# A change to a kernel

A Trainium2 kernel in raw Bass. Each change is traced through the code before it is run; then its result is given, and at the end why.

## The inputs

From the reference program:

~~~python
D_MODEL = 1024
BATCH = 1
SEQ = 256
DEPTH = 2
DEC_BATCH = 8
DEC_SEQ = 4
PAST_LEN = 1024
PAGE_SIZE = 128
N_EVEN = (DEPTH + 1) // 2
N_ODD = DEPTH // 2
H_A = 8
D_A = 64
Q_BLOCK = 128
MIX_A = H_A * D_A
H_B = 4
DK_B = 128
DV_B = 128
CONV_W = 4
DELTA_CHUNK = 64
CONV_DIM = H_B * (2 * DK_B + DV_B)
MIX_B = H_B * DV_B
MIX_EVEN = MIX_A + MIX_B
EVEN_WIDTHS = (MIX_A, MIX_A, MIX_A, H_A, CONV_DIM, H_B, H_B, MIX_B)
EVEN_PROJ = MIX_A * 3 + H_A + CONV_DIM + 2 * H_B + MIX_B
D_C = 2 * D_MODEL
H_C = 8
GD_C = D_C // H_C
CHUNK_C = 128
N_GROUPS = 4
EXPERTS_PER_GROUP = 8
N_EXPERTS = N_GROUPS * EXPERTS_PER_GROUP
TOP_K_INNER = 2
D_EXPERT = 256
EPS = 1e-6
kernel_name = 'fox_deltanet_gmlp_hmoe_step'
~~~

The reference program's inputs, by name, type and shape:

~~~text
x_prompt: float32 [1, 256, 1024]
x_sample: float32 [8, 4, 1024]
cache_k: float32 [1, 80, 128, 8, 64]
cache_v: float32 [1, 80, 128, 8, 64]
cache_logf: float32 [1, 80, 128, 8]
state_delta: float32 [1, 8, 4, 128, 128]
state_conv: float32 [1, 8, 3, 1536]
page_table: int32 [8, 8]
norm_mix: float32 [2, 1024]
norm_ffn: float32 [2, 1024]
norm_final: float32 [1024]
w_in_even: float32 [1, 1024, 3600]
w_out_even: float32 [1, 1024, 1024]
fox_forget_bias: float32 [1, 8]
dn_conv_w: float32 [1, 4, 1536]
dn_a_log: float32 [1, 4]
dn_dt_bias: float32 [1, 4]
dn_norm_w: float32 [1, 128]
w_in_odd: float32 [1, 1024, 4096]
gm_ln_w: float32 [1, 2048]
gm_ln_b: float32 [1, 2048]
gm_spatial_w: float32 [1, 8, 128, 128]
gm_spatial_b: float32 [1, 8, 128]
w_out_odd: float32 [1, 2048, 1024]
moe_router_group: float32 [2, 1024, 4]
moe_router_expert: float32 [2, 1024, 32]
moe_w_gate: float32 [2, 32, 1024, 256]
moe_w_up: float32 [2, 32, 1024, 256]
moe_w_down: float32 [2, 32, 256, 1024]
~~~

## The kernel

This version passes the check below. Parts that the changes do not touch are left out, as marked.

~~~python
from contextlib import ExitStack
import concourse.bass as bass
from concourse import mybir
F32 = mybir.dt.float32
I32 = mybir.dt.int32
ALU = mybir.AluOpType
ACT = mybir.ActivationFunctionType
AX = mybir.AxisListType
P = 128
D = 1024
KD = D // P
TP, NB, QS = 256, 8, 4
TS = NB * QS
T = TP + TS
TOK = [(0, 128), (128, 128), (256, TS)]
EPS = 1e-6
HA, DA = 8, 64
NPAIR = HA // 2
NPAGE, PG = 8, 128
HB, DB = 4, 128
# ... lines 21 to 65 left out
def build(nc, t):
    ctx = ExitStack()
    with ctx:
# ... lines 69 to 74 left out
        ps = ctx.enter_context(nc.psum_tensor("ps", [P, 8, 512], F32))
# ... lines 76 to 86 left out
        lvl = sb("lvl", [P, 7, P])
# ... lines 88 to 107 left out
        ut, one = cum[:, 0:P], cum[:, P:2 * P]
        same, utS, negTS, negQS = (msk[:, i, :] for i in range(4))
# ... lines 110 to 118 left out
        gg = col(262, 12).rearrange("p (t h) -> p t h", t=3)
# ... lines 120 to 142 left out
        qkT = wk(0, 8, T)
# ... lines 144 to 146 left out
        A = 10692
# ... lines 148 to 166 left out
        ktok = htok[:, :, 0:512]
        vtok = htok[:, :, 512:1024]
        mixT = hT
# ... lines 170 to 172 left out
        dMT = wk(A + 1536, 3, HB, P)
# ... lines 174 to 179 left out
        dLT = wk(A + 4608, 3, HB, P)
# ... lines 181 to 187 left out
        vb, wkT, wv = vdt, dT, dLT
# ... lines 189 to 221 left out
        lvf = lvl[:, :, :].rearrange("p a b -> p (a b)")
# ... lines 223 to 247 left out
        def bc(ap, shape):
            return ap.to_broadcast(shape)
# ... lines 250 to 323 left out
        def inv_tiles(l):
            return (0, 1, 2) if l < 2 else (0, 1)
# ... lines 326 to 328 left out
            m = TOK[i][1]
            if i < 2:
                return ps[:, 2 * w + i, :].rearrange("p (h c) -> p h c", h=HB)
            return ps[0:m, 6 + (w > 0), (w == 2) * P:(w == 2) * P + HB * m].rearrange("p (h c) -> p h c", h=HB)
        def kk_ps(i, w):
# ... lines 334 to 347 stand in the diff
        block = ctx.enter_context(nc.Block())
        @block.sync
        def _(sp):
            for i, (r0, n) in enumerate(TOK):
                src = t["x_prompt"][0, r0:r0 + n, :] if i < 2 else t["x_sample"].rearrange("b q d -> (b q) d")
                sp.dma_start(x[0:n, i, :], src).then_inc(s.x_loaded, 16)
# ... lines 354 to 362 left out
            for dst, src in small:
                sp.dma_start(dst, src).then_inc(s.small_loaded, 16)
            def load(sl, src):
                sp.dma_start(ring[:, sl, :].rearrange("p (a b) -> p a b", a=src.shape[1]) if len(src.shape) == 3
                             else ring[:, sl, :], src).then_inc(s_w[sl], 16)
            def even_used(u):
                if u < 14:
                    sp.wait_ge(s.proj_ps, 2 * (u + 1))
                elif u < 17:
# ... lines 372 to 374 left out
            def odd_used(j):
                if j < 8:
                    sp.wait_ge(s.gm_v_ps, v_no("s0" if j < 4 else "s1"))
                elif j < 16:
                    sp.wait_ge(s.gm_u_ps, u_no("s0" if j < 12 else "s1" if j < 14 else (3, 1)))
                elif j < 23:
# ... lines 381 to 386 left out
            def moe_load(layer, r, u, which=None):
# ... lines 388 to 390 left out
                w = m[layer, e:e + 1] if which is None else m[layer, bass.ds(which, 1)]
# ... lines 392 to 448 left out
            for dst, src in rest:
                sp.dma_start(dst, src).then_inc(s.rest_loaded, 16)
# ... lines 451 to 456 left out
            def page_no(t, bl):
                n = (4 * (t // NPAGE) + bl) * NPAGE + t % NPAGE
                return sp.value_load(ptab[0:1, n:n + 1], min_val=0, max_val=ck.shape[0] - 1)
            def k_batch(t):
# ... lines 461 to 463 left out
                elif t == 3:
                    sp.wait_ge(s.dl_ss_ps, 1)
                elif t > 3:
                    sp.wait_ge(s.kt_ps, 4 * (t - 4) + 4)
                for bl in range(4):
                    page = pages[t, bl] if (t, bl) in pages else page_no(t, bl)
                    sp.dma_start(kbuf[t % 4][bl:P:4].rearrange("p j c -> p (j c)"), ck[bass.ds(page, 1)]
                                 .rearrange("a (p j) h d -> (a p) (j h d)", j=4)).then_inc(s_k[t % 4], 16)
            for t_ in range(2 * NPAGE):
                if t_ == 4:
                    for t1 in range(4, 16):
                        for bl in range(4):
                            pages[t1, bl] = page_no(t1, bl)
# ... lines 477 to 480 left out
            sp.wait_ge(s.sa_o, 6)
            sp.wait_ge(s.pa_o, HA)
# ... lines 483 to 519 left out
            for j, i in enumerate(ROWS_FIRST):
                r0, m = TOK[i]
                sp.wait_ge(s.h_ready, rows_no(4) + j + 1)
                dst = t["y_prompt"][0, r0:r0 + m, :] if i < 2 else t["y_sample"].rearrange("b q d -> (b q) d")
                sp.dma_start(dst, htok[0:m, i, :]).then_inc(s.out_misc, 16)
# ... lines 525 to 623 left out
        def _(pe):
# ... lines 625 to 647 left out
            def out_proj(j, c):
# ... lines 649 to 651 left out
                for i in range(2):
                    for hf in range(2):
                        mm(ps[:, 2 * i + hf, :], mixT[:, 2 * j + c, P * i:P * (i + 1)],
                           w[:, c, 512 * hf:512 * (hf + 1)],
                           start=(j == 0 and c == 0), stop=False)
                if c == 1:
                    for e in range(2):
                        for qr in range(4):
                            last = mm(ps[TS * qr:TS * (qr + 1), 4, 0:QC], mixT[:, 2 * j + e, TP:T],
# ... lines 661 to 663 left out
            def out_last(lhs, w, c0, stop_sem):
                for e in range(2):
                    for qr in range(4):
                        last = mm(ps[TS * qr:TS * (qr + 1), 4, 0:QC], lhs[:, c0 + e, TP:T],
# ... lines 668 to 697 left out
            def norm_sums(bank, src, heads, done):
                for j in range(heads):
                    g, e = j % QE, j // QE
                    last = mm(ps[EC * g:EC * (g + 1), bank, 0:T], osel[:, 1 - e:EC + 1 - e], src[:, j, :],
                              start=e == 0, stop=j + QE >= heads)
                last.then_inc(done, 1)
            def norm_row(j):
                return bc(ident[:, EC * (j % QE) + j // QE:EC * (j % QE) + j // QE + 1], [P, P])
            def to_rows(src, i, bank):
                r0, m = TOK[i]
                for c in range(4):
                    last = tr(ps[0:m, bank, P * c:P * (c + 1)], src[:, c, r0:r0 + m], ident[:, :])
                last.then_inc(s.kv_ps, 1)
            for c in range(28):
# ... lines 712 to 729 left out
                if c >= 25:
# ... lines 731 to 740 left out
                    to_rows(qkT[:, 4:8], c - 25, 4)
# ... lines 742 to 752 left out
            def past_sums(grp):
                if grp == 0:
                    pe.wait_ge(s.ks_done, 1)
                for half in range(2):
                    for before in range(2):
                        for g in range(4):
                            pg = 4 * half + g
                            o = ps[32 * g:32 * (g + 1), 7 - grp, P * half:P * (half + 1)].rearrange("p (j a) -> p j a", j=4)
                            if before == 0:
                                last = mm(o, lfp[:, grp, pg, :], ut.rearrange("p (a j) -> p j a", j=4), start=True,
                                          stop=pg == 0)
                            elif pg:
                                last = mm(o, acc[:, grp, 32 * (pg - 1):32 * pg], one.rearrange("p (j a) -> p j a", j=4),
                                          start=False, stop=True)
                last.then_inc(s.first_ps, 1)
            def pa_scores(h):
# ... lines 769 to 773 left out
                mm(b[:, 0:P], maskA[:, h, 0:P], ut, start=True, stop=False, skip_group_check=True)
                mm(b[:, P:P + TP], bc(nlf[:, 0, h:h + 1], [P, P]), cum[:, 0:TP], start=False, stop=False,
                   skip_group_check=True)
                mm(b[:, 2 * P:P + TP], maskA[:, h, P:2 * P], ut, start=False, stop=False, skip_group_check=True)
                for qb, c0, nk in ((0, 0, P), (1, P, TP)):
                    last = mm(b[:, c0:c0 + nk], qkT[o:o + 64, pr, P * qb:P * (qb + 1)], qkT[o:o + 64, 4 + pr, 0:nk],
                              start=False, stop=True, skip_group_check=True)
# ... lines 781 to 788 left out
            def pa_out(h):
# ... lines 790 to 796 left out
                mm(b[:, 0:TP], vtok[:, 0, P * pr:P * (pr + 1)], pPT[:, h % 2, 0:TP], start=True, stop=False,
                   skip_group_check=True)
                mm(b[:, P:TP], vtok[:, 1, P * pr:P * (pr + 1)], pPT[:, h % 2, TP:384], start=False, stop=True,
                   skip_group_check=True).then_inc(s.pa_o_ps, 1)
            for h in range(HA + 2):
                if h < HA:
# ... lines 803 to 814 stand in the diff
                t = n // 4
# ... lines 816 to 837 stand in the diff
                    pe.wait_ge(s.sa_exp, 3)
                for w in range(2):
                    mm(ps[:, w, :], rep_q[0:TS, :], cbias[0:TS, grp, 512 * w:512 * (w + 1)], start=True, stop=False,
                       skip_group_check=True)
                o = ps[:, 2, 0:TS]
                mm(o, rep_q[0:TS, :], bc(cbias[0:TS, grp, 1023:1024], [TS, TS]), start=True, stop=False,
                   skip_group_check=True)
                mm(o, lfn[0:TS, :], utS, start=False, stop=False, skip_group_check=True)
# ... lines 846 to 868 stand in the diff
                    last = mm(decay_cols(i, 1), one if i < 2 else same, gg[0:m, i, :], start=True, stop=True)
                last.then_inc(s.dl_cols_ps, 1)
            def key_products(i):
                r0, m = TOK[i]
                for w in range(2):
                    for h in range(HB):
                        last = mm(kk_ps(i, w)[:, h, :], cv[:, 4 + h, r0:r0 + m],
                                  cv[:, (4 if w == 0 else 0) + h, r0:r0 + m], start=True, stop=True)
                last.then_inc(s.dl_kk_ps, 1)
            def k_scores_own(grp):
# ... lines 879 to 886 stand in the diff
                        pe.wait_ge(s.sa_exp, 3 * grp + j // 4 + 1)
                    if j == 8:
                        last = tr(ps[0:TS, 7, 0:P], sS[:, 1024:1056], ident[:, :])
                    else:
                        last = tr(ps[:, 5 + j // 4, P * (j % 4):P * (j % 4 + 1)], sS[:, P * j:P * (j + 1)], ident[:, :])
                if 8 in js:
                    last.then_inc(s.sa_pt_ps, 1)
            def values(grp):
                for qd in range(2):
                    pe.wait_ge(s_v[qd], 256 * (grp + 1))
                    for j in range(4):
                        for bl in range(4):
                            mm(ps[32 * bl:32 * bl + 32, 7, :], sPT[:, 4 * qd + j, 32 * bl:32 * bl + 32],
                               vquad[:, qd, bl, j], start=qd == 0 and j == 0, stop=False, skip_group_check=True)\
                                .then_inc(s.vpage_free, 1)
                for bl in range(4):
                    last = mm(ps[32 * bl:32 * bl + 32, 7, :], sPT[0:TS, 8, 32 * bl:32 * bl + 32], vtok[0:TS, 2, :],
                              start=False, stop=True, skip_group_check=True)
                last.then_inc(s.sa_o_ps, 1)
            def outputs_turned(grp):
                pe.wait_ge(s.sa_o, 3 * grp + 1)
                for c in range(NPAIR):
                    last = tr(ps[:, 5, P * c:P * (c + 1)], sO[:, P * c:P * (c + 1)], ident[:, :])
                last.then_inc(s.sa_o_ps, 1)
            pe.wait_ge(s.dl_qk, 8)
            for grp in range(2):
# ... lines 913 to 945 stand in the diff
                    pe.wait_ge(s.dl_eR, 3)
                    pe.wait_ge(s.dl_dt, 12)
                    key_products(0)
                    outputs_turned(1)
                    delta_rows(4)
# ... lines 951 to 961 stand in the diff
                    u = inv_ps(i, 0)
                    m = TOK[i][1]
                    for h in range(HB):
# ... lines 965 to 970 stand in the diff
                    for h in range(HB):
                        if 0 < l < 6:
                            mm(inv_ps(i, 1)[:, h, :], dTT[0:m, i, h, 0:m], dU[0:m, i, h, 0:m], start=True, stop=True)
                    for h in range(HB):
# ... lines 975 to 1007 left out
            def o_prompt(h):
# ... lines 1009 to 1011 left out
                for i in range(2):
                    mm(b[:, P * i:P * (i + 1)], wv[:, i, h, :], dQK[:, i, h, :], start=(i == 0), stop=False,
                       skip_group_check=True)
                mm(b[:, P:TP], Sp[:, 0, h, :], cv[:, h, P:TP], start=False, stop=False, skip_group_check=True)
            def o_sample(h):
                o, hs = ps[:, 6 + h % 2, TP:T], slice(TS * h, TS * (h + 1))
                mm(o, q4[hs, :], ident[hs, hs], start=False, stop=False, skip_group_check=True)
                mm(o, v4[hs, :], dq4[hs, :], start=False, stop=True, skip_group_check=True).then_inc(s.dl_o_ps, 1)
# ... lines 1020 to 1060 left out
            out_last(mixT, cview(17), 6, s.gm_o_ps)
            def moe(layer, n):
# ... lines 1063 to 1079 left out
                mm(rk, one[0:1, :], bc(esr[0:1, :].rearrange("p (o e) -> p o e", o=1), [1, 3, NE]), start=True, stop=False,
                   skip_group_check=True)
                spin(0, 14)
                pe.wait_ge(s.rt_oh, layer + 1)
                mm(rk[:, 0:2, :], ut, ohs[:, 0:2, :], start=False, stop=False, skip_group_check=True)
                mm(rk[:, 2, :], ut[0:TS, :], ohs[0:TS, 2, :], start=False, stop=False, skip_group_check=True)
                mm(rk[:, 1:3, :], one, bc(ohs[:, 0:1, :], [P, 2, NE]), start=False, stop=False, skip_group_check=True)
                mm(rk[:, 2, :], one, ohs[:, 1, :], start=False, stop=True, skip_group_check=True).then_inc(s.rank_ps, 1)
# ... lines 1088 to 1399 left out
            def out_rows(j):
# ... lines 1401 to 1410 left out
                for e in range(2):
                    for qr in range(4):
                        last = mm(ps[TS * qr:TS * (qr + 1), 4, 0:QC], uT[:, 2 * j + e, TP:T],
# ... lines 1414 to 1426 left out
        def _(act):
# ... lines 1428 to 1436 left out
            def hT_odd(n_, k):
                act.wait_ge(s.hT_ps, KD * n_ + k + 1)
                if n_ % 2:
                    A_(hT[:, k, :], ps[:, x_bank(k), 0:T], ACT.Copy).then_inc(s.hT_act, 1)
                else:
                    A_(hT[:, k, :], ps[:, k, 0:T], ACT.Copy, scale=nw[:, n_, k:k + 1]).then_inc(s.hT_act, 1)
            def scale_rows(n_, i):
                m = TOK[i][1]
                act.wait_ge(s.rr_done, rms_no(n_) + 1)
                A_(htok[0:m, i, :].rearrange("t (k p) -> t p k", k=KD), x[0:m, i, :].rearrange("t (p k) -> t p k", k=KD),
                   ACT.Copy, scale=rr[0:m, 3 * n_ + i:3 * n_ + i + 1]).then_inc(s.h_ready, 1)
# ... lines 1448 to 1479 left out
            def silu_conv(c):
                act.wait_ge(s.conv_raw, c + 1)
                A_(cv[:, c, 0:TP], craw[:, c, 0:TP], ACT.Silu)
                A_(cv[:, c, TP:T].rearrange("p (b w) -> p b w", b=NB),
                   craw[:, c, XS:XS + NB * 7].rearrange("p (b w) -> p b w", b=NB)[:, :, 0:4],
                   ACT.Silu).then_inc(s.conv_done, 1)
            for c in range(28):
                act.wait_ge(s.proj_ps, c + 1)
                b = ps[:, c % 4, :]
                if c < 12:
                    A_(xc[:, c, 3:XS], b[:, 0:TP], ACT.Copy)
                    A_(xc[:, c, XS:XC].rearrange("p (b w) -> p b w", b=NB)[:, :, 3:7],
                       b[:, TP:T].rearrange("p (b w) -> p b w", b=NB), ACT.Copy).then_inc(s.proj_done, 1)
                elif c < 16:
                    A_(gT[:, c - 12, :], b[:, 0:T], ACT.Silu).then_inc(s.proj_done, 1)
                elif c < 24:
                    A_(qkT[:, c - 16, :], b[:, 0:T], ACT.Copy, scale=DA ** -0.5 if c < 20 else 1.0)\
                        .then_inc(s.proj_done, 1)
                else:
                    A_(vT[:, c - 24, :], b[:, 0:T], ACT.Copy).then_inc(s.proj_done, 1)
# ... lines 1500 to 1505 left out
                if c == 14:
                    act.wait_ge(s.proj_done, NCT)
                    A_(cs27[:, :, 0:24].rearrange("p c (b w) -> p c b w", b=NB),
                       xc[:, :, XS:XC].rearrange("p c (b w) -> p c b w", b=NB)[:, :, :, 4:7], ACT.Copy)\
                        .then_inc(s.cs27, 1)
                    A_(cs27[:, :, 24:27], xc[:, :, TP:TP + 3], ACT.Copy).then_inc(s.cs27, 1)
# ... lines 1512 to 1517 left out
            def store_rows(i):
                r0, m = TOK[i]
                for nm, src in (("k", ktok), ("v", vtok)):
                    if i < 2:
                        dst = t[nm + "_prompt"][0, 0, r0:r0 + m].rearrange("l h d -> l (h d)")
                    else:
                        dst = t[nm + "_sample"][0].rearrange("b l h d -> (b l) (h d)")
                    act.dma_start(dst, src[0:m, i, :]).then_inc(s.out_misc, 16)
                dst = t["logf_prompt"][0, 0, r0:r0 + m] if i < 2 else t["logf_sample"][0].rearrange("b l h -> (b l) h")
                act.dma_start(dst, lf[0:m, i, :]).then_inc(s.out_misc, 16)
            act.wait_ge(s.kv_ps, 5)
            A_(vtok[:, 1, :], ps[:, 1, :], ACT.Copy).then_inc(s.kv_copied, 1)
            ch(A_(fz1[:, 0:1], epsb, ACT.Exp))
            for h in range(HA):
# ... lines 1532 to 1534 left out
                for qb, c0, nk in ((0, 0, P), (1, P, TP)):
                    j = 2 * h + qb
                    act.wait_ge(s.pa_max, 2 * h + 2)
                    A_(pP[:, h % 2, c0:c0 + nk], b[:, c0:c0 + nk], ACT.Exp, bias=pmax[:, j:j + 1],
                       accum_out=psm[:, j:j + 1]).then_inc(s.pa_exp, 1)
                act.wait_ge(s.pa_pt_ps, h + 1)
                A_(pPT[:, h % 2, :], ps[:, 2 + h % 2, 0:384], ACT.Copy).then_inc(s.pa_pt, 1)
# ... lines 1542 to 1549 stand in the diff
                                  .rearrange("p w j a -> p (w j) a"),
                                  ps[32 * g:32 * (g + 1), 7 - grp, 0:2 * P].rearrange("p (w j a) -> p (w j) a", w=2, j=4), ACT.Copy)
                    last.then_inc(s.ks_done, 1)
            act.wait_ge(s.cst_done, 1)
            act.dma_start(t["conv_sample"][0].rearrange("b w c -> (b w) c"), cst[0:24, :]).then_inc(s.out_misc, 16)
            act.dma_start(t["conv_prompt"][0, 0], cst[24:27, :]).then_inc(s.out_misc, 16)
            def k_tile(m):
                act.wait_ge(s.kt_ps, m + 1)
                if m == 4:
                    act.wait_ge(s.out_misc, 16 * 11)
                if m >= 8 and m % 4 == 0:
                    act.wait_ge(s.kpage_free, m // 4 - 1)
                A_(kpT[m // 4 % 2][:, m % 4].rearrange("p c (b a) -> p c a b", b=4),
                   ps[:, kt_bank(m), :].rearrange("p (c a b) -> p c a b", c=NPAIR, b=4), ACT.Copy).then_inc(s.kt_act, 1)
            for grp in range(2):
                for m in range(36 * grp, 32 * grp + 32, 2):
                    k_tile(m)
                act.wait_ge(s.sa_max, grp + 1)
                for q in range(2):
                    A_(sS[:, 512 * q:512 * (q + 1)].rearrange("p (j a g) -> p j g a", j=4, g=4),
                       ps[:, q, :].rearrange("p (j g a) -> p j g a", j=4, g=4), ACT.Exp, bias=pmax[:, 16 + grp:17 + grp],
# ... lines 1571 to 1583 stand in the diff
                src = ps[:, i, :].rearrange("p (h c) -> p h c", h=HB)[:, :, 0:m]
                A_(eR[:, i, :, 0:m], src, ACT.Exp).then_inc(s.dl_eR, 1)
            act.wait_ge(s.dl_cols, 1)
            ch(A_(egc, gcc, ACT.Exp))
            A_(kdc, kdc, ACT.Exp).then_inc(s.dl_cols, 1)
            for i in range(3):
# ... lines 1590 to 1595 stand in the diff
                for h in range(HB):
                    A_(kbe[0:m, i, h, :], kdt[0:m, i, h, :], ACT.Copy, scale=bex[0:m, i, h:h + 1])
                    A_(vb[0:m, i, h, :], vb[0:m, i, h, :], ACT.Copy, scale=beta[0:m, i, h:h + 1])
            act.wait_ge(s.dl_cols, 2)
            for i in range(3):
                m = TOK[i][1]
                for h in range(HB):
                    last = A_(kdt[:, i, h, :] if i < 2 else k4[TS * h:TS * (h + 1), :], kdt[0:m, i, h, :], ACT.Copy,
                              scale=kdc[0:m, i, h:h + 1])
            last.then_inc(s.dl_scaled, 1)
            for i in range(3):
                act.wait_ge(s.dl_w_ps, i + 1)
                src = ps[:, 2 * i + 1, :].rearrange("p (h c) -> p h c", h=HB)
                if i < 2:
                    A_(wkT[:, i], src, ACT.Copy).then_inc(s.dl_w, 1)
                else:
                    act.wait_ge(s.pool_chain, consts_made + 3)
                    A_(wqd[:, :, 0, :, 0:QS], src[:, :, 0:TS].rearrange("p h (b q) -> p h b q", q=QS), ACT.Copy).then_inc(s.dl_w, 1)
            act.wait_ge(s.dl_s_ps, 2)
            A_(q4, ps[:, 4, 0:P], ACT.Copy).then_inc(s.dl_w, 1)
            for h in range(HB):
                act.wait_ge(s.dl_o_ps, h + 1)
                A_(oT[:, h, :], ps[:, 6 + h % 2, 0:T], ACT.Copy).then_inc(s.dl_o, 1)
# ... lines 1619 to 1626 left out
            def moe(layer, n_):
                norm_stats(n_)
                act.wait_ge(s.rl_ps, 2 * layer + 1)
                A_(lgT[0:36, :], ps[0:36, 4, 0:T], ACT.Copy).then_inc(s.rl_sb, 1)
# ... lines 1631 to 1637 left out
                def round_(r, part, ask=None):
# ... lines 1639 to 1641 left out
                    def rows_in(q):
                        for k in range(1, KD, 2):
                            W(s.g_ps, KD * NQ, KD * q + k + 1)
                            w = P + EC if first and q == X_TURN else P
                            A_(xgT[q % 2][:, k, 0:w], ps[:, row_bank(k), 0:w], ACT.Copy, scale=nw[:, n_, k:k + 1])\
                                .then_inc(s.xga, 1)
                    def turn(q):
# ... lines 1649 to 1656 left out
                        A_(avT[:, q % 2], ps[:, 2, 0:FT * P].rearrange("p (f c) -> p f c", f=FT), ACT.Copy)\
# ... lines 1658 to 1664 left out
                        A_(ysb[:, 0:512], ps[:, 3, :], ACT.Copy).then_inc(s.y_ev, 1)
                        if first and q == 0:
                            for a in (0, 2):
                                act.wait_ge(s.spb_ps, 4 * layer + a + 1)
                                A_(spb[:, a, :], ps[:, (5, 6, 7, 2)[a], 0:T], ACT.Copy).then_inc(s.spb_act, 1)
                        if first and q == X_TURN - 1:
                            act.wait_ge(s.hot_ps, 4 * layer + 1)
                            A_(hot_pT, ps[:, 7, 0:T], ACT.Copy).then_inc(s.hot_act, 1)
                        if first and q == X_TURN:
                            act.wait_ge(s.hot_ps, 4 * layer + 3)
                            A_(hot_y, ps[:, 7, 0:QC], ACT.Copy).then_inc(s.hot_act, 1)
# ... lines 1676 to 1713 left out
            def gelu(ev, dst, sums):
                if ev in ("s0", "s1"):
                    for qr in range(4):
                        un = 4 * (ev == "s1") + qr
                        acc_ = {"accum_out": lsum[0:TS, 16 + un:17 + un]} if sums else {}
                        last = A_(dst[0:TS, 2, QC * un:QC * (un + 1)], ps[TS * qr:TS * (qr + 1), 4, 0:QC], ACT.Gelu,
                                  scale=rr[0:TS, 8:9], **acc_)
                else:
                    n, i = ev
                    acc_ = {"accum_out": lsum[:, 8 * i + n:8 * i + n + 1]} if sums else {}
                    last = A_(dst[:, i, 512 * n:512 * (n + 1)], ps[:, (2 * n + i) % 4, :], ACT.Gelu,
# ... lines 1725 to 1744 left out
            for c in range(NU):
                h, e = c // 2, c % 2
                act.wait_ge(s.gm_t_ps, c + 1)
                A_(uT[:, c, :], ps[:, 7 if e == 0 else 5 + h % 2, 0:T], ACT.Copy).then_inc(s.gm_t, 1)
# ... lines 1749 to 1751 left out
        def _(dve):
# ... lines 1753 to 1809 left out
            ch(V.tensor_tensor(fz3, fz3, bc(biasrow.rearrange("p (o c) -> p o c", o=1), [P, 3, 16]), ALU.add))
            ch(V.tensor_scalar(fb, fz, -1.0, None, ALU.mult))
            V.tensor_tensor(fa, fz, fb, ALU.max).then_inc(s.fz_copied, 1)
            def gates():
# ... lines 1814 to 1817 left out
                ch(V.scalar_tensor_tensor(gg, fz3[:, :, 8:12], 0.0, fb3[:, :, 8:12], ALU.max, ALU.add))
                ch(V.scalar_tensor_tensor(gg, gg, -1.0, bc(expa.rearrange("p (o c) -> p o c", o=1), [P, 3, 4]),
# ... lines 1820 to 1822 left out
                V.tensor_copy(lfn[0:TS, :].rearrange("p (b h q) -> p b h q", b=4, h=HA),
                              bc(nlf[0:TS, 2, :].rearrange("p (b h q) -> p b h q", b=1, q=1), [TS, 4, HA, QS]))\
                    .then_inc(s.cw_done, 1)
            dve.wait_ge(s.cw_done, 2)
            W_ = XC - 3
            for c in range(NCT):
# ... lines 1829 to 1831 left out
                for w in range(CW):
                    sc = cwc[:, w * NCT + c:w * NCT + c + 1]
                    src = xc[:, c, w:w + W_]
                    if w == 0:
                        ch(V.tensor_scalar(craw[:, c, 0:W_], src, sc, None, ALU.mult))
                    elif w < CW - 1:
                        ch(V.scalar_tensor_tensor(craw[:, c, 0:W_], src, sc, craw[:, c, 0:W_], ALU.mult, ALU.add))
                    else:
                        V.scalar_tensor_tensor(craw[:, c, 0:W_], src, sc, craw[:, c, 0:W_], ALU.mult, ALU.add)\
# ... lines 1841 to 1843 left out
            for b in range(NB):
                for c in range(NPAIR):
                    for e in range(2):
                        o = 8 * c + 4 * e
                        last = V.tensor_copy(qz[64 * e:64 * e + 64, NPAIR * b + c, o:o + QS],
                                             qkT[64 * e:64 * e + 64, c, TP + QS * b:TP + QS * (b + 1)])
            ch(last)
            for h in range(HA):
# ... lines 1852 to 1859 left out
            for pg in range(NPAGE):
                dst, src = acc[:, :, 32 * pg:32 * pg + 32], lfp[:, :, pg, :]
                if pg == 0:
                    last = V.tensor_copy(dst, src)
                else:
                    last = V.tensor_tensor(dst, src, acc[:, :, 32 * pg - 32:32 * pg], ALU.add)
                ch(last)
            V.tensor_copy(rep_q[0:TS, :].rearrange("p (b q) -> p b q", q=QS),
                          bc(ident[0:TS, 0:TS].rearrange("p (b q) -> p b q", q=1), [TS, TS, QS])).then_inc(s.ks_done, 1)
            def rows_copied(n, dst, i, bank):
                m = TOK[i][1]
                dve.wait_ge(s.kv_ps, n)
                V.tensor_copy(dst[0:m, i, :], ps[0:m, bank, :]).then_inc(s.kv_copied, 1)
            for j in range(8):
# ... lines 1874 to 1876 left out
                if j in (2, 5, 7):
                    rows_copied(j // 3 + 1, ktok, j // 3, 4)
            rows_copied(4, vtok, 0, 0)
            rows_copied(6, vtok, 2, 2)
            dve.wait_ge(s.cw_done, 3)
            for h in range(HA + 2):
                if h < HA:
                    dve.wait_ge(s.pa_s_ps, h + 1)
                    for qb, c0, nk in ((0, 0, P), (1, P, TP)):
# ... lines 1886 to 1888 left out
                    for qb, c0, nk in ((0, 0, P), (1, P, TP)):
# ... lines 1890 to 1897 left out
                if h >= 2:
                    g, o = h - 2, 64 * (h % 2)
                    dve.wait_ge(s.pa_o_ps, h - 1)
                    V.tensor_copy(mixT[o:o + 64, g // 2, 0:TP], ps[o:o + 64, 4 + g % 2, 0:TP]).then_inc(s.pa_o, 1)
            for g in range(2):
                last = V.tensor_copy(eg[0:TS, g, :].rearrange("p (b h q) -> p b h q", b=4, h=HA),
                                     bc(ident[0:TS, 16 * g:16 * g + 16].rearrange("p (b h q) -> p b h q", h=1, q=QS),
                                        [TS, 4, HA, QS]))
            last.then_inc(s.cst_done, 1)
            def k_tile(m):
                dve.wait_ge(s.kt_ps, m + 1)
                if m == 5:
                    dve.wait_ge(s.out_misc, 16 * 11)
                if m >= 8 and m % 4 == 1:
                    dve.wait_ge(s.kpage_free, m // 4 - 1)
                V.tensor_copy(kpT[m // 4 % 2][:, m % 4].rearrange("p c (b a) -> p c a b", b=4),
                              ps[:, kt_bank(m), :].rearrange("p (c a b) -> p c a b", c=NPAIR, b=4)).then_inc(s.kt_dve, 1)
            def delta_rows(j):
                i, (r0, m) = j // 2, TOK[j // 2]
                dve.wait_ge(s.dl_tok_ps, j + 1)
                V.tensor_copy((ktok if j % 2 == 0 else vtok)[0:m, i, :], ps[0:m, row_bank_of(j), :]).then_inc(s.dl_tok, 1)
# ... lines 1919 to 1932 left out
            def key_products(i):
                m = TOK[i][1]
                dve.wait_ge(s.dl_kk_ps, i + 1)
                dve.wait_ge(s.dl_dtx, i + 1)
                for w, dst in ((0, dLT), (1, dQK)):
                    src = kk_ps(i, w)
                    if i == 2 and w:
                        for h in range(HB):
                            last = V.tensor_tensor(dq4[TS * h:TS * (h + 1), :], src[:, h, :], dDT[0:m, i, h, 0:m], ALU.mult)
                        last.then_inc(s.dl_kk, 1)
                    else:
                        V.tensor_tensor(dst[0:m, i, :, 0:m], src, dDT[0:m, i, :, 0:m], ALU.mult).then_inc(s.dl_kk, 1)
            for grp in range(2):
                for m in range(36 * grp + 1, 32 * grp + 32, 2):
                    k_tile(m)
# ... lines 1948 to 1958 stand in the diff
                if grp == 0:
# ... lines 1960 to 1995 stand in the diff
                    dve.wait_ge(s.dl_u_ps, inv_no(l, i))
                    V.tensor_tensor(dU[0:m, i, :, 0:m], inv_ps(i, 0),
# ... lines 1998 to 2004 stand in the diff
                        dve.wait_ge(s.dl_u, inv_no(0, i))
                        V.tensor_tensor(dT[0:m, i, :, 0:m], idb(m), dU[0:m, i, :, 0:m], ALU.subtract).then_inc(s.dl_t, 1)
                        dve.wait_ge(s.dl_t_ps, inv_no(0, i))
                        V.tensor_tensor(dTT[0:m, i, :, 0:m], idb(m), inv_ps(i, 2), ALU.subtract).then_inc(s.dl_t, 1)
                        continue
# ... lines 2010 to 2019 left out
            V.tensor_tensor(wqd[:, :, 1, :, 0:QS], cv[:, 0:HB, TP:T].rearrange("p h (b q) -> p h b q", q=QS),
# ... lines 2021 to 2035 left out
            ch(V.tensor_tensor(Sp[:, 1], Sp[:, 0], bc(eR[:, 1, :, P - 1:P], [P, HB, P]), ALU.mult))
# ... lines 2037 to 2042 left out
            for h in range(HB):
                last = V.tensor_tensor(S04[:, :, h, :], S04[:, :, h, :],
                                       bc(eR[:, 2, h, QS - 1:TS:QS].rearrange("p (b o) -> p b o", o=1), [P, NB, P]),
# ... lines 2046 to 2052 left out
            for h in range(HB):
                dve.wait_ge(s.dl_oss_ps, 2 + h)
                V.tensor_tensor(mixT[:, 4 + h, :], gT[:, h, :], ps[:, (5, 6, 7, 5)[h], 0:T], ALU.mult).then_inc(s.dl_mixed, 1)
# ... lines 2056 to 2073 left out
            def first_of(dst, eq, width, base):
                rv = bc(rev[:, NE - width:NE].rearrange("p (o c) -> p o c", o=1), [P, 3, width])
                ch(V.tensor_tensor(eq, eq, rv, ALU.mult))
                ch(V.tensor_reduce(mr, eq, AX.X, ALU.max))
                ch(V.tensor_tensor(dst, eq, bc(mr, [P, 3, width]), ALU.is_equal))
            def moe(layer, n_):
# ... lines 2080 to 2090 left out
                V.tensor_tensor(d4, lg[:, :, 0:NG], bc(m4, [P, 3, NG]), ALU.subtract).then_inc(s.rt_e4x, 1)
                dve.wait_ge(s.rt_e4x, 2 * layer + 1)
                ch(V.tensor_scalar(eq4, d4, 0.0, None, ALU.is_ge))
                rv = bc(rev[:, NE - NG:NE].rearrange("p (o c) -> p o c", o=1), [P, 3, NG])
                ch(V.tensor_tensor(eq4, eq4, rv, ALU.mult))
                ch(V.tensor_reduce(mr, eq4, AX.X, ALU.max))
                ch(V.tensor_tensor(oh4, eq4, bc(mr, [P, 3, NG]), ALU.is_equal))
                ch(V.tensor_scalar(pen, oh4, BIG, -BIG, ALU.mult, ALU.add))
                for g in range(NG):
                    last = V.tensor_tensor(lem[:, :, EG * g:EG * (g + 1)], lg[:, :, NG + EG * g:NG + EG * (g + 1)],
                                           bc(pen[:, :, g:g + 1], [P, 3, EG]), ALU.add)
                ch(last)
                ch(V.tensor_reduce(v1, lem, AX.X, ALU.max))
                ch(V.tensor_tensor(eqa, lem, bc(v1, [P, 3, NE]), ALU.is_equal))
# ... lines 2105 to 2107 left out
                ch(V.tensor_tensor(eqa, lem, bc(v2, [P, 3, NE]), ALU.is_equal))
# ... lines 2109 to 2129 left out
                def swap():
# ... lines 2131 to 2143 left out
                    V.tensor_tensor(moved, oh12, bc(shift.rearrange("p (t a e) -> p t a e", t=1, a=1), [P, 3, 2, NE]),
# ... lines 2145 to 2151 left out
                    V.tensor_tensor(spq12, spq12, bc(dsp, [P, 3, 2, NQ]), ALU.add).then_inc(s.meta_rdy, 1)
                    dve.wait_ge(s.meta_rdy, 2 * layer + 2)
                def slots_of_turns():
                    for to, from_ in ((spq1, sp1), (spq2, sp2)):
                        last = V.tensor_tensor(to[:, :, 1:NQ], bc(from_, [P, 3, NQ - 1]),
# ... lines 2157 to 2332 left out
            for h in range(HC):
                dve.wait_ge(s.ws_ps, 4 * (h // 4 + 1))
                V.tensor_tensor(wmT[:, h, :], ps[:, 6, P * (h % 4):P * (h % 4 + 1)], ut, ALU.mult).then_inc(s.ws_done, 1)
# ... lines 2336 to 2399 left out
~~~

## The check

Each version is built for the chip and then run in the instruction-level simulator with its race detector on. The run must end, and the outputs must be finite and agree with the reference within bounds. A version can fail by a data race, a semaphore race, a deadlock, NaN or inf, wrong values, a read of memory that it has not written, or a refusal by the build. The simulator fills memory that was never written with NaN and refuses most reads of bytes that still belong to an earlier tile.

## Change 1, to the kernel above

~~~diff
--- before.py
+++ after.py
@@ -334,14 +334,19 @@
             m = TOK[i][1]
             b, o = ((0, 0), (1, 0))[w] if i == 0 else ((2, 0), (7, 0))[w] if i == 1 else (6, P * (w + 1))
             return ps[0:m, b, o:o + HB * m].rearrange("p (h c) -> p h c", h=HB)
+        def kt_bank(n):
+            order = (3, 4, 5, 7, 6)
+            return order[n % 5] if n < 32 else (3, 4, 7, 3)[n - 32] if n < 36 else order[(n - 36) % 5]
+        def kt_before(n):
+            return n - 5 if n < 32 or n >= 41 else (-1, -1, -1, 32, 35, 33, -1, -1, -1)[n - 32]
+        def kt_by_act(n):
+            return n % 2 == 0 and not 32 <= n < 36
+        def kt_count(n):
+            return sum(kt_by_act(a) == kt_by_act(n) for a in range(n + 1))
         def decay_cols(i, w):
             return ps[0:TOK[i][1], 3, 16 * w + 4 * i:16 * w + 4 * i + 4]
         def row_bank_of(j):
-            return (3, 4, 4, 3, 4, 3)[j]
-        def kt_bank(n):
-            return 3 + (n % 5 if n < 32 else n % 2 if n < 36 else (n - 36) % 5)
-        def kt_before(n):
-            return n - 5 if n < 32 or n >= 41 else n - 2 if n < 38 else -1
+            return (3, 4, 7, 4, 3, 4)[j]
         HOT_BANK = (5, 6, 7, 2)
         def row_bank(k):
             return 5 + k % 3
@@ -803,12 +808,14 @@
                     pa_scores(h)
                 if h == 1:
                     conv_rows()
+                if h == HA:
+                    past_sums(1)
                 if 1 <= h <= HA:
                     pa_transposes(h - 1)
                 if h >= 2:
                     pa_out(h - 2)
-                if h in (4, 5):
-                    past_sums(h - 4)
+                if h == 4:
+                    past_sums(0)
             pe.wait_ge(s.pa_o, HA)
             pe.wait_ge(s.cst_done, 2)
             def k_transpose(n):
@@ -816,22 +823,22 @@
                 if n % 4 == 0:
                     pe.wait_ge(s_k[t % 4], 64 * (t // 4 + 1))
                 if kt_before(n) >= 0:
-                    pe.wait_ge((s.kt_act, s.kt_dve)[kt_before(n) % 2], kt_before(n) // 2 + 1)
+                    pe.wait_ge(s.kt_act if kt_by_act(kt_before(n)) else s.kt_dve, kt_count(kt_before(n)))
                 for c in range(NPAIR):
                     last = tr(ps[:, kt_bank(n), P * c:P * (c + 1)], kbuf[t % 4][:, n % 4, P * c:P * (c + 1)], ident[:, :])
                 last.then_inc(s.kt_ps, 1)
             def page_cols(pg):
                 return ps[:, pg // 4, :].rearrange("p (j g a) -> p g j a", g=4, j=4)[:, pg % 4]
-            def k_scores(t):
+            def k_scores(t, done=None):
                 grp, pg = t // NPAGE, t % NPAGE
-                pe.wait_ge(s.kt_act, 2 * t + 2)
-                pe.wait_ge(s.kt_dve, 2 * t + 2)
+                pe.wait_ge(s.kt_act, kt_count(4 * t + 2 if t != 8 else 30))
+                pe.wait_ge(s.kt_dve, kt_count(4 * t + 3))
                 for c in range(NPAIR):
                     for bl in range(4):
                         last = mm(page_cols(pg)[32 * bl:32 * bl + 32],
                                   qz[:, NPAIR * (4 * grp + bl) + c, :], kpT[t % 2][:, :, c, 32 * bl:32 * bl + 32],
                                   start=False, stop=False, skip_group_check=True)
-                last.then_inc(s.kpage_free, 1)
+                last.then_inc(s.kpage_free if done is None else done, 1)
             def past_bias(grp):
                 pe.wait_ge(s.ks_done, grp + 2)
                 if grp:
@@ -846,23 +853,22 @@
                 mm(o, eg[0:TS, grp, :], negQS, start=False, stop=False, skip_group_check=True)
             def delta_rows(j):
                 i, (r0, m) = j // 2, TOK[j // 2]
-                if j == 3:
+                if j >= 3:
+                    pe.wait_ge(s.dl_tok, (2, 3, 4)[j - 3])
+                if j == 4:
                     pe.wait_ge(s.dl_cols, 1)
-                elif j >= 2:
-                    pe.wait_ge(s.dl_tok, (2, 2, 3, 4)[j - 2])
                 for c in range(4):
                     last = tr(ps[0:m, row_bank_of(j), P * c:P * (c + 1)], cv[:, (4 if j % 2 == 0 else 8) + c, r0:r0 + m],
                               ident[:, :])
                 last.then_inc(s.dl_tok_ps, 1)
-            def decay_sums():
-                for i in range(3):
-                    m = TOK[i][1]
-                    tri = ut if i < 2 else utS
-                    for h in range(HB):
-                        last = mm(ps[:, i, P * h:P * h + m], bc(gg[0:m, i, h:h + 1], [m, P]), tri,
-                                  start=True, stop=True)
-                    last.then_inc(s.dl_R_ps, 1)
-                pe.wait_ge(s.dl_tok, 1)
+            def decay_sums(i):
+                m = TOK[i][1]
+                tri = ut if i < 2 else utS
+                for h in range(HB):
+                    last = mm(ps[:, i, P * h:P * h + m], bc(gg[0:m, i, h:h + 1], [m, P]), tri,
+                              start=True, stop=True)
+                last.then_inc(s.dl_R_ps, 1)
+            def decay_columns():
                 for i in range(3):
                     m = TOK[i][1]
                     mm(decay_cols(i, 0), ut if i < 2 else utS, gg[0:m, i, :], start=True, stop=True)
@@ -879,8 +885,8 @@
                 for bl in range(4):
                     for c in range(NPAIR):
                         last = mm(ps[32 * bl:32 * bl + 32, 2, 0:TS], qz[:, NPAIR * (4 * grp + bl) + c, :],
-                                  qkT[:, 4 + c, TP:T], start=False, stop=(bl == 3 and c == 3), skip_group_check=True)
-                last.then_inc(s.sa_s_ps, 1)
+                                  qkT[:, 4 + c, TP:T], start=False, stop=False, skip_group_check=True)
+                last.then_inc(s.kpage_free, 1)
             def weights_turned(grp, js):
                 for j in js:
                     if j % 4 == 0:
@@ -913,33 +919,36 @@
                 for n in range(36 * grp, 32 * grp + 32):
                     if n == 4:
                         past_bias(0)
+                        pe.wait_ge(s.ks_done, 3)
                     if n == 38:
                         pe.wait_ge(s.sa_o, 3)
                     k_transpose(n)
                     if n % 4 == 2 and n > 32 * grp + 2:
                         k_scores(n // 4 - 1)
-                k_scores(8 * grp + 7)
                 k_scores_own(grp)
+                k_scores(8 * grp + 7, s.sa_s_ps)
                 if grp == 0:
-                    k_transpose(32)
-                    k_transpose(33)
-                    pe.wait_ge(s.kt_act, 16)
-                    pe.wait_ge(s.kt_dve, 16)
-                    weights_turned(0, range(9))
-                    k_transpose(34)
+                    for n in (32, 33, 34):
+                        k_transpose(n)
+                    weights_turned(0, range(8))
                     k_transpose(35)
+                    pe.wait_ge(s.kt_dve, kt_count(34))
+                    weights_turned(0, (8,))
                     pe.wait_ge(s.sa_pt, 1)
                     values(0)
                     past_bias(1)
                     outputs_turned(0)
                 else:
-                    delta_rows(0)
-                    delta_rows(1)
-                    pe.wait_ge(s.kt_act, 32)
-                    pe.wait_ge(s.kt_dve, 32)
-                    weights_turned(1, range(9))
-                    decay_sums()
-                    delta_rows(2)
+                    for j in range(3):
+                        delta_rows(j)
+                    weights_turned(1, range(4))
+                    decay_sums(0)
+                    weights_turned(1, range(4, 8))
+                    decay_sums(1)
+                    pe.wait_ge(s.dl_tok, 3)
+                    weights_turned(1, (8,))
+                    decay_sums(2)
+                    decay_columns()
                     pe.wait_ge(s.sa_pt, 2)
                     values(1)
                     delta_rows(3)
@@ -951,11 +960,10 @@
                     key_products(1)
                     delta_rows(5)
                     key_products(2)
-            pe.wait_ge(s.sa_o, 6)
-            pe.wait_ge(s.dl_tok, 6)
-            pe.wait_ge(s.dl_kk, 6)
             for l in range(7):
                 for i in inv_tiles(l):
+                    if l == 0:
+                        pe.wait_ge(s.dl_kk, 2 if i < 2 else 6)
                     pe.wait_ge(s.dl_mt, inv_no(l, i))
                     if l:
                         pe.wait_ge(s.dl_t, 2 * inv_no(l - 1, i))
@@ -965,6 +973,9 @@
                         last = mm(u[:, h, :], dMT[0:m, i, h, 0:m], dT[0:m, i, h, 0:m] if l else ident[0:m, 0:m],
                                   start=True, stop=True)
                     last.then_inc(s.dl_u_ps, 1)
+                if l == 0:
+                    pe.wait_ge(s.sa_o, 6)
+                    pe.wait_ge(s.dl_tok, 6)
                 for i in inv_tiles(l):
                     m = TOK[i][1]
                     pe.wait_ge(s.dl_u, inv_no(l, i))
@@ -1542,8 +1553,8 @@
                 if h < 3:
                     act.wait_ge(s.kv_copied, 6)
                     store_rows(h)
-                if h in (5, 6):
-                    grp = h - 5
+                if h in (5, HA - 1):
+                    grp = h // (HA - 1)
                     act.wait_ge(s.first_ps, 6 + grp)
                     for g in range(4):
                         last = A_(cbias[0:TS, grp, :].rearrange("p (w j g a) -> p w j g a", w=2, j=4, g=4)[:, :, :, g]
@@ -1571,13 +1582,9 @@
                        accum_out=psx[:, 3 * grp + q:3 * grp + q + 1]).then_inc(s.sa_exp, 1)
                 A_(sS[:, 1024:1056], ps[:, 2, 0:TS], ACT.Exp, bias=pmax[:, 16 + grp:17 + grp],
                    accum_out=psx[:, 3 * grp + 2:3 * grp + 3]).then_inc(s.sa_exp, 1)
-                if grp == 0:
-                    k_tile(32)
                 act.wait_ge(s.sa_pt_ps, grp + 1)
                 ch(A_(sPT[:, 0:8, :], ps[:, 5:7, :].rearrange("p a (b c) -> p (a b) c", c=P), ACT.Copy))
                 A_(sPT[0:TS, 8, :], ps[0:TS, 7, 0:P], ACT.Copy).then_inc(s.sa_pt, 1)
-                if grp == 0:
-                    k_tile(34)
             for i in range(3):
                 m = TOK[i][1]
                 act.wait_ge(s.dl_R_ps, i + 1)
@@ -1590,6 +1597,21 @@
                 m = TOK[i][1]
                 act.wait_ge(s.dl_dt, 4 * (i + 1))
                 A_(dDT[0:m, i, :, 0:m], dDT[0:m, i, :, 0:m], ACT.Exp).then_inc(s.dl_dtx, 1)
+            def rows_copied(j):
+                i, m = j // 2, TOK[j // 2][1]
+                act.wait_ge(s.dl_tok_ps, j + 1)
+                A_((ktok if j % 2 == 0 else vtok)[0:m, i, :], ps[0:m, row_bank_of(j), :], ACT.Copy).then_inc(s.dl_tok, 1)
+            rows_copied(3)
+            act.wait_ge(s.sa_o_ps, 4)
+            for e in range(2):
+                dst = mixT[64 * e:64 * e + 64, 0:NPAIR, TP + 16:TP + 32].rearrange("p c (b q) -> p c b q", b=4)
+                for c in range(NPAIR):
+                    src = ps[64 * e:64 * e + 64, 5, P * c:P * (c + 1)].rearrange("p (b j) -> p b j", b=4)
+                    last = A_(dst[:, c], src[:, :, 8 * c + 4 * e:8 * c + 4 * e + 4], ACT.Copy)
+                last.then_inc(s.sa_o, 1)
+            rows_copied(4)
+            rows_copied(5)
+            act.wait_ge(s.dl_tok, 6)
             act.wait_ge(s.dl_scaled, 1)
             for i in range(3):
                 m = TOK[i][1]
@@ -1948,11 +1970,11 @@
                 dve.wait_ge(s.sa_s_ps, grp + 1)
                 V.tensor_reduce(pmax[:, 16 + grp:17 + grp], ps[:, 0:3, :].rearrange("p a b -> p (a b)")[:, 0:1056],
                                 AX.X, ALU.max, negate=True).then_inc(s.sa_max, 1)
-                if grp == 0:
-                    k_tile(33)
-                else:
-                    delta_rows(0)
-                    delta_rows(1)
+                for j in range(3):
+                    if grp == 0:
+                        k_tile(32 + j)
+                    else:
+                        delta_rows(j)
                 dve.wait_ge(s.sa_exp, 3 * grp + 3)
                 ch(V.tensor_reduce(psm[:, 16 + grp:17 + grp], psx[:, 3 * grp:3 * grp + 3], AX.X, ALU.add))
                 ch(V.reciprocal(pinv[:, 16 + grp:17 + grp], psm[:, 16 + grp:17 + grp]))
@@ -1960,36 +1982,32 @@
                     k_tile(35)
                 else:
                     decays()
-                    delta_rows(2)
                 dve.wait_ge(s.sa_o_ps, 2 * grp + 1)
                 V.tensor_scalar(sO, ps[:, 7, :], pinv[:, 16 + grp:17 + grp], None, ALU.mult).then_inc(s.sa_o, 1)
                 if grp:
-                    delta_rows(3)
-                    key_products(0)
-                dve.wait_ge(s.sa_o_ps, 2 * grp + 2)
+                    continue
+                dve.wait_ge(s.sa_o_ps, 2)
                 for e in range(2):
-                    dst = mixT[64 * e:64 * e + 64, 0:NPAIR, TP + 16 * grp:TP + 16 * grp + 16]\
-                        .rearrange("p c (b q) -> p c b q", b=4)
+                    dst = mixT[64 * e:64 * e + 64, 0:NPAIR, TP:TP + 16].rearrange("p c (b q) -> p c b q", b=4)
                     for c in range(NPAIR):
                         src = ps[64 * e:64 * e + 64, 5, P * c:P * (c + 1)].rearrange("p (b j) -> p b j", b=4)
                         last = V.tensor_copy(dst[:, c], src[:, :, 8 * c + 4 * e:8 * c + 4 * e + 4])
                     last.then_inc(s.sa_o, 1)
-            delta_rows(4)
-            key_products(1)
-            delta_rows(5)
-            key_products(2)
+            def inv_m(l, tiles):
+                for i in tiles:
+                    m = TOK[i][1]
+                    V.tensor_tensor(dMT[0:m, i, :, 0:m], dLT[0:m, i, :, 0:m],
+                                    bc(lvl[0:m, l, 0:m].rearrange("p (o c) -> p o c", o=1), [m, HB, m]),
+                                    ALU.mult).then_inc(s.dl_mt, 1)
+            for i in range(3):
+                key_products(i)
+                dve.wait_ge(s.dl_kk, 2 * i + 2)
+                inv_m(0, (i,))
             dve.wait_ge(s.dl_cols, 2)
             V.tensor_tensor(bex, beta, egc, ALU.mult).then_inc(s.dl_scaled, 1)
             dve.wait_ge(s.dl_kk, 6)
             def idb(m):
                 return bc(ident[0:m, 0:m].rearrange("p (o c) -> p o c", o=1), [m, HB, m])
-            def inv_m(l):
-                for i in inv_tiles(l):
-                    m = TOK[i][1]
-                    V.tensor_tensor(dMT[0:m, i, :, 0:m], dLT[0:m, i, :, 0:m],
-                                    bc(lvl[0:m, l, 0:m].rearrange("p (o c) -> p o c", o=1), [m, HB, m]),
-                                    ALU.mult).then_inc(s.dl_mt, 1)
-            inv_m(0)
             for l in range(7):
                 for i in inv_tiles(l):
                     m = TOK[i][1]
@@ -1998,7 +2016,7 @@
                                     bc(beta[0:m, i, :].rearrange("p (h o) -> p h o", o=1), [m, HB, m]),
                                     ALU.mult).then_inc(s.dl_u, 1)
                 if l < 6:
-                    inv_m(l + 1)
+                    inv_m(l + 1, inv_tiles(l + 1))
                 for i in inv_tiles(l):
                     m = TOK[i][1]
                     if l == 0:
~~~

### Trace

1. Hunks in order.
   - Helpers: `kt_bank` uses order (3,4,5,7,6), with 32..35 on banks 3,4,7,3. `kt_before`, `kt_by_act` and `kt_count` are rewritten or new. `row_bank_of` becomes (3,4,7,4,3,4).
   - PE pa loop: `past_sums(1)` moves to h=8, bank 6.
   - `k_transpose`/`k_scores`: waits go through `kt_count`; `done` may be `sa_s_ps`.
   - `delta_rows`: new `dl_tok`/`dl_cols` waits. `decay_sums(i)` is split and `decay_columns` is new.
   - `k_scores_own`: no stop, increments `kpage_free`.
   - PE main: a `ks_done` 3 wait at n=4, and a new order in both groups.
   - Inversion: its three leading waits are split.
   - ACT: cbias at h=5,7; k_tile 32/34 dropped; `rows_copied(3..5)` and the group-1 mixT copy added.
   - DVE: k_tile 32..34, delta_rows 0..2, `inv_m(0)` per tile; the `sa_o_ps` 4 wait goes.

2. Counts. `kt_by_act` is even and not 32..35. ACT does 0,2..30 (16 tiles), then 36,38..62, so `kt_act` is 17 at tile 36. DVE does 16 odd tiles, then 32,33,34,35 at 17,18,19,20, and 37 at 21. ACT's loop `range(36 * grp, 32 * grp + 32, 2)` and DVE's `k_tile(32 + j)` then `k_tile(35)` follow that order. `k_scores(8)` waits `kt_count(30)`=16 and `kt_count(35)`=20; `k_scores(9)` waits 18 and 22; `k_scores(15)` waits 30 and 34. All are reachable and exact.

3. Transpose banks. For n=5..31, n-5 is on the same bank. n=32 (bank 3, after 30), 33 (bank 4, after 31) and 34 (bank 7, after 28) have no wait of their own, but `k_scores(7)` on the same queue already waited for tiles 30 and 31. n=35 waits tile 32 at `kt_dve` 17; n=36 waits tile 35 at 20; n=37 waits tile 33. n=38 on bank 5 follows `pe.wait_ge(s.sa_o, 3)`; 39 on bank 7 follows the sO read, 40 on bank 6 follows `sa_pt` 1. n=41 waits tile 36. All are covered.

4. First trips against past_sums. Could n=3 on bank 7 overwrite group 0's sums? ACT copies them at h=5, before `pPT` of heads 6 and 7. `pa_out(7)` multiplies pPT of head 7, and PE waits `pa_o` 8 before the loop. ScalarE is strict FIFO, as the Trainium skill's ScalarE queue text in "PSUM — Partial Sum Buffer" states. The exact pa_pt wait in `pa_out` is left out, but bank 7's copy precedes any correct head-7 result. Bank 6 is copied at h=7, after that `pa_pt`, so `pa_o` does not cover it; the added `pe.wait_ge(s.ks_done, 3)` stands before n=4, the first use of bank 6. At h=7 ACT waits `first_ps` 7, which PE signals at h=8 before needing any later ACT work. No cycle.

5. `kpage_free`. After `k_scores(6)` it is 7; `k_scores_own` makes it 8 before `k_scores(7)` has read kpT[1]. Can tiles 36/37 overwrite kpT[1] too soon? ACT's k_tile(36) needs `kt_ps` 37, a transpose issued behind `k_scores(7)`, and matmuls complete in program order (the skill's TensorE page). DVE's 37 has the same guard. Tile 32 on DVE misses the `m % 4 == 1` test, but its `kt_ps` 33 comes after `k_scores(6)`, and the DVE has already waited `sa_s_ps` 1. Tile 40 needs 9, which is `k_scores(8)`; tile 60 needs 14, which is `k_scores(13)`. The early increment is harmless.

6. `sa_s_ps` now follows the last scores, so the max reads banks 0..2 complete. Stop flags: banks 0 and 1 never carried stop, and the bank 2 products keep `skip_group_check=True`; the next `start=True` opens the new group.

7. Group 0 turns. Banks 5 and 6 last held tiles 27 and 29, both copied. Bank 7 holds tile 34, guarded by `pe.wait_ge(s.kt_dve, kt_count(34))`=19. `weights_turned(0, (8,))` has j%4==0, so it waits `sa_exp` 3, and alone increments `sa_pt_ps`. DVE's tile 35 needs PE's transpose 35, which needs tile 32 and `sa_exp` 2: no cycle.

8. Group 1 turns. delta_rows 0,1,2 use banks 3,4,7, all free after `k_scores(15)`. `decay_sums(0)` writes bank 0 after `sa_exp` 4, `(1)` bank 1 after 5, `(2)` bank 2 after 6; these are exactly the exps that read those banks. Turn 8 writes bank 7 after `dl_tok` 3, when row 2 has been copied. `decay_columns` writes bank 3 after the same wait. Row 3 (bank 4) needs `dl_tok` 2; row 4 (bank 3) needs `dl_cols` 1; row 5 (bank 4) needs 4.

9. Two engines on `dl_tok`. Could ACT's row 3 stand in for DVE's row 2? PE waits `dl_tok` 3 before it ever issues row 3, so ACT's increments are 4,5,6 on every schedule. `sa_o` likewise: DVE gives 1..4, `outputs_turned(1)` waits 4, and ACT's 5 and 6 need `sa_o_ps` 4. Neither counter is ambiguous.

10. ACT order: eR, dl_cols, dl_dtx, row 3, mixT, rows 4 and 5. DVE's key_products needs only `dl_dtx`, and PE's row 5 needs only row 3. Row 5 overwrites vtok tile 2, which `values(1)` reads, but `sa_o_ps` 4 was waited first. The later scaling reads ktok/vtok rows on the same engine, and `act.wait_ge(s.dl_tok, 6)` closes that. PSUM input and SBUF output are legal for ScalarE.

11. Inversion at l=0. Is `dl_kk` 2 too little for i=1, whose key products reach 4? `inv_ps(1,0)` is bank 1, and bank 1 held `kk_ps(0,1)`; so 2 is the right count. Its data has its own `dl_mt` wait. i=2 uses bank 6, `kk_ps(2)`, waiting 6. The second pass uses banks 4, 5 and 7, after `sa_o` 6, `dl_tok` 6 and `dl_kk` 6. DVE waits `2 * i + 2` before `inv_m`, covering dLT.

12. Earlier dMT. Tile 0 can now be written before `outputs_turned(1)` has read sO, since DVE lost the `sa_o_ps` 4 wait. This matters if dMT shares bytes with sO or dDT; sO's and dDT's layout lines are left out, so no fault is shown. The decays body is also left out; PE issues the columns after all turns.

13. The riskiest new access is the split decay and turn sequence on banks 0..3 and 7; the `sa_exp` waits in `weights_turned` and `pe.wait_ge(s.dl_tok, 3)` close it. No printed line fails. The forecast is a pass, with the unseen workspace overlaps as the remaining risk.

Verdict before the run: it passes the check (chance of passing: 82 in 100).

### Result

The version passed the check. It also gave the right result on a Trainium2 chip.

## Why change 1 passed

A near version failed with a data race:

~~~text
PsumBankConflict: PSUM bank conflict (core 0): PE WRITE(ps) and the earlier Activation READ(ps) both use PSUM bank 6, partitions 0-31, and nothing orders them: the earlier instruction is Activation instruction #126 and engine PE is only synchronized with Activation instructions through #125.
Prior Instruction I-13102 : ACT Activation wait:S[first_ps]>=7 out=[dt.float32@arena_set+41060:[[42104, 32], [128, 8], [1, 32]]] in=[dt.float32@ps_set+3072:[[4096, 32], [1, 256]], 0, 1, 0] func=ActivationFunctionType.Copy 
[cut]
~~~

From that version to this one:

~~~diff
--- before.py
+++ after.py
@@ -920,4 +920,5 @@
                     if n == 4:
                         past_bias(0)
+                        pe.wait_ge(s.ks_done, 3)
                     if n == 38:
                         pe.wait_ge(s.sa_o, 3)
@@ -1611,4 +1612,5 @@
             rows_copied(4)
             rows_copied(5)
+            act.wait_ge(s.dl_tok, 6)
             act.wait_ge(s.dl_scaled, 1)
             for i in range(3):
~~~

The change moves `past_sums(1)` to `h == HA` and its ACT copy into `cbias` to `h = HA - 1`. That copy reads bank 6 (`7 - grp`) after ACT's `pPT` copy of head 7.

In the kernel before the change the copy stood at h=6, before head 7's `pPT` copy, so `pe.wait_ge(s.pa_o, HA)` covered it. Now it does not: `pa_o` depends only on work up to head 7's `pPT`. `past_bias(0)` waits `ks_done` 2, which DVE's `rep_q` increment and group 0's copy meet. Tile 4 is the first transpose into bank 6 (`order[4]`), so `pe.wait_ge(s.ks_done, 3)` before it is what orders the read and the write.

The near version lacks that line. It also lacks `act.wait_ge(s.dl_tok, 6)`, a later wait on ACT that cannot hold PE's write behind this read. Its message names the ACT read: wait `first_ps` >= 7 (`6 + grp`, grp 1), at `ps_set+3072` = 6 × 512, which is bank 6, partitions 0-31 (g=0). PE was synchronized only through #125, likely head 7's `pPT` copy. The printed part of the message does not describe the PE write; by `kt_bank` the first transpose it can be is tile 4's.

The deciding rule, from the message and the PSUM skill page: two engines using one PSUM bank in the same quadrant must be ordered. The chip result is given as right; the near version was not run on it, as far as is shown.

The trace in hindsight. The forecast was right, and step 4 decided it: "Bank 6 is copied at h=7, after that pa_pt, so pa_o does not cover it", closed by `ks_done` 3. The message confirms it.

Step 10 is false in "DVE's key_products needs only dl_dtx": the code also has `dve.wait_ge(s.dl_kk_ps, i + 1)`. No cycle follows: up to `key_products(2)` on PE and row 5 on ACT, no printed wait of either engine is on `dl_kk`, so neither waits for DVE's products.

Step 4's `pa_out` wait, step 10's identity of `kdt` and `vdt` with ktok and vtok, and step 12's places of sO and dDT rest on left-out lines. The pass settles step 12's doubt for the simulator. Step 13 names the decay split as riskiest; the near run points to step 4's place.

To carry over. When a PSUM read is moved later on its engine, check whether the semaphore that used to cover it still fires after it, and find the explicit wait before the next write to that bank by another engine.
